# A change to a kernel

A Trainium2 kernel in raw Bass. Each change is traced through the code before it is run; then its result is given, and at the end why.

## The inputs

From the reference program:

~~~python
D_MODEL = 1024
BATCH = 1
SEQ = 1024
DEPTH = 1
D_MIX = D_MODEL
SB_HEAD_DIM = 64
D_SB = D_MIX // 2
SB_HEADS = D_SB // SB_HEAD_DIM
BLOCK_Q = 128
D_LRU = D_MIX // 4
LRU_BLOCKS = 4
LRU_BLOCK = D_LRU // LRU_BLOCKS
LRU_CONV_WIDTH = 4
LRU_C = 8.0
D_CONF = D_MIX // 4
CONF_CONV_WIDTH = 31
D_IN = 3 * D_SB + 2 * D_LRU + 2 * D_CONF
N_GROUPS = 4
EXPERTS_PER_GROUP = 8
N_EXPERTS = N_GROUPS * EXPERTS_PER_GROUP
TOP_K_FINE = 2
D_EXPERT = D_MODEL // 2
MOE_BLOCK = 256
EPS = 1e-6
DEPTH_2 = 2
GRID_W = 64
CTX_LEN = 256
DEEPNORM_ALPHA = (2 * DEPTH_2) ** 0.25
DEEPNORM_BETA = (8 * DEPTH_2) ** -0.25
LN_EPS = 1e-6
N_EVEN = (DEPTH_2 + 1) // 2
N_ODD = DEPTH_2 // 2
GLA_HEADS = 4
GLA_DK = 64
GLA_DV = 128
GLA_QK_W = GLA_HEADS * GLA_DK
GLA_V_W = GLA_HEADS * GLA_DV
GLA_GATE_RANK = 16
GLA_TAU = 16.0
GLA_CHUNK = 64
MLA_HEADS = 8
MLA_NOPE = 64
MLA_ROPE = 32
MLA_V = 64
MLA_Q_RANK = 256
MLA_KV_RANK = 128
MLA_V_W = MLA_HEADS * MLA_V
MLA_SCALE = (MLA_NOPE + MLA_ROPE) ** -0.5
def setup_inputs(seed=0):
    out = dict(first_inputs(seed))
    for name, value in second_inputs(seed + 1).items():
        if name != "x":
            out[name + "_2"] = value
    return out
def setup_inputs(seed=0):
    import zlib
    import numpy as np
    out = dict(_drawn_inputs(seed))
    spreads = {}
    factors = {'k_norm_g': 2.785,
     'lru_ba': 8.0,
     'lru_bx': 6.201,
     'conf_ln_b': 4.255,
     'conf_pw_b': 2.903,
     'ctx_2': 8.0,
     'c_ctx_2': 4.153,
     'ada_b_2': 5.148,
     'gla_b_2': 8.0,
     'gla_norm_g_2': 8.0,
     'mla_q_norm_g_2': 8.0,
     'mla_w_uq_2': 6.905,
     'mla_kv_norm_g_2': 8.0,
     'sgu_b_2': 4.841}
    for name, (base, spread) in spreads.items():
        noise = np.random.default_rng([zlib.crc32(name.encode()), seed]).standard_normal(out[name].shape)
        drawn = base * np.exp(spread * noise) if base else spread * noise
        out[name] = jnp.asarray(drawn.astype(out[name].dtype))
    for name, factor in factors.items():
        out[name] = (out[name] * factor).astype(out[name].dtype)
    return out
~~~

## The kernel

This version passes the check below. Parts that the changes do not touch are left out, as marked.

~~~python
from contextlib import ExitStack
import concourse.bass as bass
from concourse import mybir
F32 = mybir.dt.float32
F32R = mybir.dt.float32r
I32 = mybir.dt.int32
U32 = mybir.dt.uint32
ALU = mybir.AluOpType
ACT = mybir.ActivationFunctionType
AX = mybir.AxisListType.X
ADD, SUB, MUL, MAX, MIN = ALU.add, ALU.subtract, ALU.mult, ALU.max, ALU.min
EPS = 1e-6
class Signal:
    settled = False
    def __init__(self, sem, step):
        self.sem, self.step, self.n, self.count = sem, step, 0, {}
    def up(self, *key):
        self.n += self.step
        assert not Signal.settled or self.count[key] == self.n, (self.sem, key)
        self.count[key] = self.n
        return self.sem, self.step
    def at(self, *key):
        return self.sem, self.count[key] if Signal.settled else self.count.get(key, 0)
class Later:
    def __init__(self, base, stage):
        self.base, self.stage = base, stage
    def up(self, *key):
        return self.base.up(self.stage, *key)
    def at(self, *key):
        return self.base.at(self.stage, *key)
# ... lines 31 to 39 left out
class On:
    def __init__(self, e):
        self.e, self.had = e, {}
    def wait_ge(self, sem, value):
        if value > self.had.get(id(sem), 0):
            self.had[id(sem)] = value
            self.e.wait_ge(sem, value)
# ... lines 47 to 49 left out
class Ring:
    def __init__(self, banks):
        self.banks, self.bank, self.before, self.empty = banks, {}, {}, {}
        self.start()
    def start(self):
        self.at, self.held = {}, {}
    def take(self, key, order):
        n = self.at.get(order, 0)
        self.at[order] = n + 1
        return self.take_bank(key, order[n % len(order)])
    def take_bank(self, key, b):
        self.bank[key] = b
        self.before[key] = self.held.get(b)
        self.held[b] = key
        return self.banks[b]
    def ps(self, *key):
        return self.banks[self.bank[key]]
# ... lines 67 to 70 left out
class Two:
    def __init__(self, hi, lo):
        self.hi, self.lo = hi, lo
T = 1024
NT = 8
# ... lines 76 to 86 left out
def constants():
# ... lines 88 to 91 left out
    parts = {
# ... lines 93 to 124 left out
def build(nc, A, out):
    constants_at = {}
    at = 0
# ... lines 128 to 134 left out
    with ctx:
# ... lines 136 to 140 left out
        PB = Ring([PSM[:, i, :] for i in range(8)])
        banks = PB.banks
# ... lines 143 to 176 left out
        def mm3(p, o, l, r, c, ls, rs, first, last):
            mm(p, o, l.hi[c][:, ls], r.hi[c][:, rs], first, False)
            mm(p, o, l.hi[c][:, ls], r.lo[c][:, rs], False, False)
            return mm(p, o, l.lo[c][:, ls], r.hi[c][:, rs], False, last)
        ALL = (0, 1, 2, 3, 4, 5, 6, 7)
        def take(p, *key, order=ALL):
            ps = PB.take(key, order)
            for count in PB.emptied(*key):
                p.wait_ge(*count)
            return ps
        def take_bank(p, b, *key):
            ps = PB.take_bank(key, b)
            for count in PB.emptied(*key):
                p.wait_ge(*count)
            return ps
# ... lines 192 to 205 left out
        class Pieces:
            def __init__(self, name, pieces, loads):
                self.pieces, self.loads = pieces, loads
                self.hi_done, self.lo_done = sig(name + "_hi"), sig(name + "_lo")
                self.prior, self.free = {}, {}
                slot = {}
                for i, (kb, _, _, _) in enumerate(pieces):
                    self.prior[i] = slot.get(kb)
                    slot[kb] = i
                self.name = name
                self.two = [self.rows(*x) for x in pieces]
            def rows(self, kb, srcs, R, n):
                w = R // 2 * n
                hi, lo = [], []
                for q in range(2):
                    h, l = self.halves(kb, w, q)
                    for r in range(R // 2):
                        hi.append(h[:, r * n:r * n + n])
                        lo.append(l[:, r * n:r * n + n])
                return Two(hi, lo)
# ... lines 226 to 232 left out
            def fetch(self, p, i, *first, found=None):
# ... lines 234 to 238 left out
                for j, (src, o, m) in enumerate(srcs):
                    p.e.dma_start(mem(self.raw(i), [R, n])[:, :, o:o + m], found if src is None else src
                                  ).then_inc(*self.loads[kb].up(self.name, i, j))
# ... lines 242 to 249 left out
            def split_scalar(self, p, i):
                kb, _, R, n = self.pieces[i]
                w = R // 2 * n
                p.wait_ge(*self.landed(i))
                for q in range(2):
                    h, _ = self.halves(kb, w, q)
                    p.e.activation(h, mem(self.raw(i), [R * n])[:, w * q:w * q + w], ACT.Copy).then_inc(*self.hi_done.up(i, q))
            def split_vector(self, p, i):
                kb, _, R, n = self.pieces[i]
                w = R // 2 * n
                p.wait_ge(*self.landed(i))
                for q in range(2):
                    h, l = self.halves(kb, w, q)
                    p.wait_ge(*self.hi_done.at(i, q))
                    p.e.tensor_tensor(l, mem(self.raw(i), [R * n])[:, w * q:w * q + w], h.bitcast(F32), SUB
                                      ).then_inc(*self.lo_done.up(i, q))
# ... lines 266 to 272 left out
        def proj3(p, key, w, col, src, t0, m=128, n=512, order=ALL):
            ps = take(p, *key, order=order)
            for c in range(8):
                last = mm3(p, ps[0:m, 0:n], w, src, c, slice(col, col + m), slice(t0, t0 + n), c == 0, c == 7)
# ... lines 277 to 283 left out
        def bn_row(p, s, i, src, arrived=None):
            if arrived is not None:
                p.wait_ge(*arrived)
            b = bnb[:, 12 * (i % 2):12 * (i % 2) + 12]
            p.e.bn_stats(b[:, 0:6], src[:, 0:512])
# ... lines 289 to 296 stand in the diff
            def all_there(self):
                return self.dve.at("lo", (self.n + self.g - 1) // self.g - 1, self.last)
# ... lines 299 to 305 stand in the diff
                    p.wait_ge(*self.pe.at(j // self.g, self.last))
            def stats_vector(self, p, arrived, q=None):
                for i in self.part(q):
                    for count in arrived(i):
                        p.wait_ge(*count)
                    bn_row(p, self.dve, i, self.get(i))
                self.mean_square_vector(p, q)
            def mean_square_vector(self, p, q=None):
                a, b = self.part(q)[0], self.part(q)[-1] + 1
                p.wait_ge(*self.dve.at("mv", b - 1))
                if not self.center:
                    p.then(p.e.tensor_tensor(sq8[:, a:b], mvv[:, a:b, 0], mvv[:, a:b, 0], MUL), self.dve, "sq", q)
                    p.e.tensor_tensor(sq8[:, a:b], sq8[:, a:b], mvv[:, a:b, 1], ADD).then_inc(*self.dve.up("ms", q))
            def stats_scalar(self, p, q=None):
                a, b = self.part(q)[0], self.part(q)[-1] + 1
                if not self.center:
                    p.wait_ge(*self.dve.at("ms", q))
                    src = sq8[:, a:b]
                else:
                    p.wait_ge(*self.dve.at("mv", b - 1))
                    src = mvv[:, a:b, 1]
                rsqrt(p, rs8[:, a:b], src, 1, self.act, "rs", q).then_inc(*self.act.up("rs", q))
            def center_vector(self, p, q=None):
                a, b = self.part(q)[0], self.part(q)[-1] + 1
                p.wait_ge(*self.act.at("rs", q))
                p.e.scalar_tensor_tensor(nb8[:, a:b], mvv[:, a:b, 0], -1.0, rs8[:, a:b], MUL, MUL).then_inc(*self.dve.up("nb", q))
            def norm_vector(self, p, q=None):
# ... lines 333 to 339 stand in the diff
                    else:
                        o = p.e.tensor_scalar(self.tmp[i], self.get(i), rs8[:, i:i + 1], None, MUL)
                    o.then_inc(*self.dve.up("norm", i))
            def norm_scalar(self, p, q=None):
# ... lines 344 to 350 stand in the diff
                    else:
                        o = p.e.activation(self.tmp[i], self.get(i), ACT.Copy, scale=rs8[:, i:i + 1])
                    o.then_inc(*self.act.up("norm", i))
# ... lines 354 to 356 left out
            def turn_tensor(self, p, half=None, cs=range(8), order=ALL):
                for q, c, m in self.blocks(half, cs):
                    ps = take(p, self.name, q, c, order=order)
                    for j in range(m):
                        i = self.g * q + j
                        p.wait_ge(*(self.dve if i % 2 else self.act).at("norm", i))
                        last = p.e.transpose(ps[:, 128 * j:128 * j + 128], self.tmp[i][:, c::8], cst("ident"))
                    last.then_inc(*self.pe.up(q, c))
            def split_scalar(self, p, half=None, cs=range(8)):
                for q, c, m in self.blocks(half, cs):
                    s_ = slice(128 * self.g * q, 128 * self.g * q + 128 * m)
                    src, h = PB.ps(self.name, q, c)[:, 0:128 * m], self.dst.hi[c][:, s_]
                    p.wait_ge(*self.pe.at(q, c))
# ... lines 370 to 376 stand in the diff
                                   self.act, "mod", q, c)
                        o = p.e.activation(h, src, ACT.Copy)
                    o.then_inc(*self.act.up("hi", q, c))
            def mod_vector(self, p, q, c, m):
                src = PB.ps(self.name, q, c)[:, 0:128 * m]
                p.wait_ge(*self.pe.at(q, c))
                p.e.tensor_scalar(src, src, self.scale[:, c:c + 1], self.shift[:, c:c + 1], MUL, ADD).then_inc(*self.dve.up("mod", q, c))
            def split_vector(self, p, half=None, cs=range(8)):
                p.wait_ge(*self.dve.at("norm", self.part(half)[-1] // 2 * 2 + 1 if self.n > 1 else 0))
# ... lines 386 to 392 stand in the diff
                        o = p.e.scalar_tensor_tensor(l, src, self.scale[:, c:c + 1], h.bitcast(F32), MUL, SUB)
                    else:
                        o = p.e.tensor_tensor(l, src, h.bitcast(F32), SUB)
                    o.then_inc(*self.dve.up("lo", q, c))
                    PB.frees((self.name, q, c), self.dve.at("lo", q, c))
        consts_in, columns_in, gates_in, g1_in = load("consts_in"), load("columns_in"), load("gates_in"), load("g1_in")
        x_in = [load(f"x{i}_in") for i in range(NT)]
        pro_pe, pro_act, pro_dve, pro_pool = sig("pro_pe"), sig("pro_act"), sig("pro_dve"), sig("pro_pool")
        g1, gq, gk = small(8), small(1), small(1)
        rows = mem(150, [256])
# ... lines 403 to 418 left out
        def prologue_pool(p):
# ... lines 420 to 423 left out
            p.e.dma_start(rows[0:31, :], A["conf_dw_w"][0]).then_inc(*columns_in.up("dw"))
            for r, nm in enumerate(("conf_dw_b", "conf_ln_g", "conf_ln_b", "conf_pw_b")):
                p.e.dma_start(rows[31 + r:32 + r, :], A[nm]).then_inc(*columns_in.up(nm))
            p.e.dma_start(rows[35:39, :], A["lru_conv_w"][0]).then_inc(*columns_in.up("cw"))
            for r, nm in enumerate(("lru_conv_b", "lru_ba", "lru_bx", "lru_lambda")):
                p.e.dma_start(rows[39 + r:40 + r, :], A[nm]).then_inc(*columns_in.up(nm))
            p.e.dma_start(rows[43:47, :], A["out_norm_g"][0].rearrange("(m n) -> m n", m=4)).then_inc(*columns_in.up("all"))
# ... lines 431 to 437 left out
        def rows_tensor(p):
# ... lines 439 to 442 left out
            last.then_inc(*pro_pe.up("rows"))
        def rows_vector(p):
            p.wait_ge(*pro_pe.at("rows"))
            p.e.tensor_copy(ct, PB.ps("rows")[:, 0:94]).then_inc(*pro_dve.up("ct"))
# ... lines 447 to 675 left out
        def lru_scalar(p):
# ... lines 677 to 682 left out
            for j in range(2):
# ... lines 684 to 700 left out
                p.e.activation(LA, LA, ACT.Exp, scale=la8[:, j:j + 1]).then_inc(*lru_act.up("a", j))
                yield
                for half in range(2):
# ... lines 704 to 707 left out
                    p.e.activation(t, t, ACT.Ln, scale=2.0).then_inc(*lru_act.up("2t", j, half))
# ... lines 709 to 711 left out
                p.e.activation(LT, LT, ACT.Exp, scale=0.5).then_inc(*lru_act.up("root", j))
# ... lines 713 to 840 left out
        def conf_pool(p):
            p.wait_ge(*pro_pe.at("rows"))
# ... lines 843 to 846 left out
        DV, DVD = mem(96, [NT, 512]), mem(TB, [NT, 512])
# ... lines 848 to 937 left out
        def weighted_tensor(p, s):
# ... lines 939 to 946 left out
            for kb in range(2 * g + 2):
                parts = [(DV, 0, 256)] if kb < 2 * g else [(DVD, 0, 128), (DV, 128, 128)] if kb == 2 * g else [(DVD, 128, 128)]
# ... lines 949 to 1166 left out
        def w_out_vector(p):
# ... lines 1168 to 1176 left out
            for i in range(NT):
                p.wait_ge(*x_in[i].at("again"))
                for q in range(2):
                    s_ = slice(512 * q, 512 * q + 512)
                    p.wait_ge(*wo_pe.at(i, q))
                    p.e.tensor_tensor(X[:, i, s_], PB.ps("wo", i, q), X[:, i, s_], ADD).then_inc(*wo_dve.up("x", i, q))
# ... lines 1183 to 1444 left out
            p.then(p.e.tensor_tensor(o, o, iota, ADD), rt_dve, "at", *key)
            p.then(p.e.tensor_reduce(idx, o, AX, MIN), rt_dve, "first", *key)
# ... lines 1447 to 1451 left out
        def router_vector(p):
# ... lines 1453 to 1518 left out
            for i in range(4):
                s_ = slice(4 * i, 4 * i + 4)
                e.tensor_tensor(SL[:, s_, :], cst("iota").unsqueeze(1).broadcast_to([128, 4, 128]),
                                SLOT[:, s_].unsqueeze(2).broadcast_to([128, 4, 128]), ALU.is_equal).then_inc(*rt_dve.up("in slot", i))
# ... lines 1523 to 1545 left out
            p.then(e.tensor_reduce(SPARE, RIVAL, AX, ADD), rt_dve, "order")
            e.tensor_copy(ORDER, SPARE[:, HEADS:32]).then_inc(*rt_dve.up("experts in order"))
        def table_vector(p):
# ... lines 1549 to 1556 left out
            p.e.tensor_copy(TROW, ROW).then_inc(*rt_dve.up("rows"))
# ... lines 1558 to 1630 left out
        def experts_sync(p):
            first = {0: [ada_pe.at(9), h2_rest_out.at(7), n2_pe.at("t", 1, 7)], 1: [ada_pe.at(10)], 2: [ada_pe.at(11)], 3: [ada_pe.at(8)], 4: [n2_pe.at("logits", 1)], 5: [n2_pe.at("logits", 1), ada_out.at(3)], 6: [ada_pe.at(7)]}
            whose = {r: r for r in range(HEADS)}
            for i in range(len(pieces)):
# ... lines 1635 to 1644 left out
                if i == len(pieces) // 2:
                    p.wait_ge(*rt_dve.at("rows"))
# ... lines 1647 to 1657 left out
        def scatter(p, n):
            k = n % 2
            p.wait_ge(*rt_dve.at("rows"))
# ... lines 1661 to 1691 left out
        def turn_tensor(p, n):
            k = n % 2
            p.wait_ge(*rows_in[k].at(n))
            for q in range(2):
                ps = take_bank(p, q, "x", n, q)
                for c in range(4):
                    last = p.e.transpose(ps[:, 128 * c:128 * c + 128], XGB[k][:, 4 * q + c::8], cst("ident"))
                last.then_inc(*moe_pe.up("x", n, q))
# ... lines 1700 to 1752 left out
        def ahead(mine):
# ... lines 1754 to 1894 left out
        def overflow_sync(p):
            for b in range(NOV):
# ... lines 1897 to 1899 left out
                for v, (nm, c, n) in enumerate((GW, UW, DW)):
                    p.e.dma_start(OVW[v], A[nm][0, bass.ds(expert, 1)].rearrange("a (p c) n -> p (a c) n", c=c)
                                  if not isinstance(p.e, Still) else None).then_inc(*ov_w[v].up(b))
# ... lines 1903 to 1956 left out
        def overflow_scalar(p):
            for b in range(NOV):
# ... lines 1959 to 1962 left out
                p.e.activation(SGB[k], banks[2], ACT.Silu).then_inc(*ov_act.up("silu", b))
# ... lines 1964 to 1966 left out
                p.e.activation(HTB[k], banks[4].rearrange("p (a b) -> p a b", a=4), ACT.Copy).then_inc(*ov_act.up("h", b))
# ... lines 1968 to 1970 left out
                p.e.activation(YBE[k][:, 512:1024], banks[6], ACT.Copy).then_inc(*ov_act.up("y", b))
        def overflow_vector(p):
            for b in range(NOV):
# ... lines 1974 to 1984 left out
                p.e.tensor_tensor(HDB[k], banks[3], SGB[k], MUL).then_inc(*ov_dve.up("hd", b))
# ... lines 1986 to 1988 left out
                p.e.tensor_copy(YBE[k][:, 0:512], banks[5]).then_inc(*ov_dve.up("y", b))
# ... lines 1990 to 2025 left out
        LK, GG = mem(142, [1280]), mem(147, [4, 1024])
# ... lines 2027 to 2073 left out
        def context_stats_vector(p):
            nC.stats_vector(p, lambda i: [ctx_in.at()])
            p.wait_ge(*mods_in.at("l1", 1))
            for key in SCL:
                p.e.tensor_scalar(SCL[key], SCL[key], 1.0, None, ADD).then_inc(*ev_dve.up("scale", key))
        def context_norm_scalar(p):
# ... lines 2080 to 2082 left out
            p.wait_ge(*ev_dve.at("scale", "l1"))
        def context_vector(p):
            p.wait_ge(*ev_dve.at("scale", "l1"))
# ... lines 2086 to 2156 left out
        def by_channels(p, who, name, j, m, ctx_too, beside, steps=1):
            for src, nrm, t0, o, n in tiles(name, ctx_too):
                ps, dst = PB.ps(name, j, o)[0:m, 0:n], even_dst(name, j, o, n)
# ... lines 2160 to 2172 left out
        def values_by_chunks(p, tiles_, w, nrm, group, order, then=None):
# ... lines 2174 to 2286 left out
        STG = [mem(96, [512]), mem(98, [512])]
# ... lines 2288 to 2356 left out
        def fill_scalar(p):
            for n in range(2 * len(FILLS) + 2):
                if n and n % 2 == 0:
# ... lines 2360 to 2362 left out
                    if name == "gg":
# ... lines 2364 to 2367 left out
                        dst = GG[:, j, o - 256:o + 256]
                    else:
                        if f >= 10:
                            p.wait_ge(*mg_out[f % 2].at(f - 2))
                        dst = STG[f % 2]
                    p.e.activation(dst, PB.ps(name, j, o), ACT.Copy).then_inc(*ev_act.up(name, j, o))
# ... lines 2374 to 2452 left out
        def factors_scalar(p, u):
# ... lines 2454 to 2458 left out
            p.e.activation(QM, E1[:, 256:1280], ACT.Exp, scale=1.0 / 16).then_inc(*gl_act.up("qm", u))
            p.wait_ge(*gl_act.at("qm", u))
            p.e.activation(KM, E1[:, 256:1280], ACT.Exp, scale=-1.0 / 16).then_inc(*gl_act.up("km", u))
        def keys_scalar(p, u):
            p.wait_ge(*gl_dve.at("kd", u, 0))
            p.wait_ge(*gl_dve.at("kd", u, 1))
            p.e.activation(KD, KD, ACT.Exp, scale=1.0 / 16).then_inc(*gl_act.up("kd", u))
        def queries_scalar(p, u):
# ... lines 2467 to 2472 left out
            p.e.activation(QE, GB[:, 256:1280], ACT.Exp, scale=1.0 / 16).then_inc(*gl_act.up("qe", u))
# ... lines 2474 to 2477 left out
        def differences_vector(p, u):
            k = u % 2
            end, ce = ((63, 255), (0, 0))[k]
# ... lines 2481 to 2942 left out
        STEPS = [(hp, half, i) for hp in range(4) for half in range(2) for i in range(10)]
# ... lines 2944 to 3086 left out
        HI_Y = {60: 0, 61: 1, 62: 2, 63: 3, 64: 4, 65: 5, 67: 6}
        HI_W = {69: 0, 71: 1}
# ... lines 3089 to 3126 left out
        def sums_tensor(p, t):
# ... lines 3128 to 3131 left out
            end = t == len(STEPS) - 1
            p.wait_ge(*ml_pool.at(t - 1 if end else t))
# ... lines 3134 to 3139 left out
        def latent_scalar(p):
            p.wait_ge(*up_pe.at("mv", 9))
            for t in range(len(STEPS) + 6):
                if t < 80:
                    for hd in range(2):
# ... lines 3145 to 3148 left out
                        p.e.activation(PT[t % 4][:, hd, :], PB.ps("s", t, hd), ACT.Exp, scale=SCALE).then_inc(*ml_act.up("e", t, hd))
# ... lines 3150 to 3154 left out
                if 0 <= t - 5 < 80 and STEPS[t - 5][2] == 9:
# ... lines 3156 to 3161 left out
                    p.e.activation(RSUM, RSUM, ACT.Exp, scale=-1.0).then_inc(*ml_act.up("r", hp, half))
# ... lines 3163 to 3175 left out
        def latent_pool(p):
            up_done(p)
            for t, (hp, half, i) in enumerate(STEPS[:-1]):
                if i % 5:
# ... lines 3180 to 3184 left out
                    if i % 5 == 1:
                        if g == 15:
                            p.wait_ge(*ml_dve.at("y", 2, 1))
                        elif g >= 2:
# ... lines 3189 to 3191 left out
                        p.wait_ge(*ml_pool.at(t - 1))
                        a = sums
# ... lines 3194 to 3201 stand in the diff
                self.pe, self.act, self.dve, self.pool = sig(name + "_pe"), sig(name + "_act"), sig(name + "_dve"), sig(name + "_pool")
                self.w_in = [load(name + f"_w{n}_in") for n in range(len(loads))]
                self.rows_in = [load(name + "_gate_in"), load(name + "_ln_g_in"), load(name + "_ln_b_in")]
            def weights_sync(self, p, order=(0, 1)):
                for q in order:
                    a, b = self.loads[q]
                    p.e.dma_start(self.W[:, a:b, :], self.wv[:, a:b, :]).then_inc(*self.w_in[q].up())
            def weights_there(self, p, j):
                for (a, b), arrived in zip(self.loads, self.w_in):
# ... lines 3211 to 3218 left out
            def hi_y(self, p, j):
                p.e.activation(self.parts[0].hi[j], self.tile(j), ACT.Copy).then_inc(*self.act.up("y", j))
            def hi_w(self, p, j):
                self.weights_there(p, j)
                p.e.activation(self.parts[1].hi[j], self.W[:, j, :], ACT.Copy).then_inc(*self.act.up("w", j))
# ... lines 3224 to 3232 left out
            def split_scalar(self, p):
                self.before(p)
                for j in range(8):
                    if j not in self.made[0]:
                        self.hi_y(p, j)
                for j in range(8):
                    if j not in self.made[1]:
                        self.hi_w(p, j)
            def split_vector(self, p):
                self.before(p)
                for j in range(8):
                    if j not in self.made[0]:
                        self.lo_y(p, j)
# ... lines 3246 to 3258 stand in the diff
                                last = mm3(p, ps[:, :], y, w, j, slice(128 * i, 128 * i + 128), slice(512 * q, 512 * q + 512),
# ... lines 3260 to 3265 stand in the diff
                    rsqrt(p, rs8[:, i:i + 1], mvv[:, i, 1:2], 1, self.act, i).then_inc(*self.act.up("r", i))
                    p.wait_ge(*self.dve.at("nb", i))
                    p.wait_ge(*self.act.at("r", i))
                    for s_ in self.columns(i):
                        p.e.activation(self.x(i)[:, s_], self.x(i)[:, s_], ACT.Identity, scale=rs8[:, i:i + 1], bias=nb8[:, i:i + 1]
                                       ).then_inc(*self.act.up("x", i, s_.start))
                    beside(i)
            def columns(self, i):
                return [slice(0, 512), slice(512, 1024)] if i == NT - 1 else [slice(0, 1024)]
            def vector(self, p, beside=lambda i: None):
                self.before(p)
                p.wait_ge(*self.rows_in[0].at())
                for i in range(NT):
                    p.wait_ge(*self.arrived(i))
                    for q in range(2):
                        s_ = slice(512 * q, 512 * q + 512)
# ... lines 3282 to 3284 left out
                        p.then(p.e.tensor_tensor(self.tmps[q], PB.ps("post", self.layer, i, q), self.G[:, s_], MUL), self.dve, "t", i, q)
                        PB.frees(("post", self.layer, i, q), self.dve.at("t", i, q))
                        p.e.scalar_tensor_tensor(self.x(i)[:, s_], self.x(i)[:, s_], float(4 ** 0.25), self.tmps[q], MUL, ADD
                                                 ).then_inc(*self.dve.up("x", i, q))
                    p.wait_ge(*self.dve.at("x", i, 1))
                    bn_row(p, self.dve, i, self.x(i))
# ... lines 3291 to 3299 stand in the diff
                    p.e.tensor_tensor(x, x, self.P2[:, s_], ADD).then_inc(*s.up("rows", i, s_.start))
            def pool_rows(self, p):
                for q in range(1, 3):
# ... lines 3303 to 3317 stand in the diff
            p.wait_ge(*ml_pe.at("sum", 79))
            gla_done(p)
        post0 = Post("post0", 0, "even_w_out_2", mem(48, [8, 1024]), (112, 116, 122), [mem(163, [512]), mem(165, [512])],
# ... lines 3321 to 3328 stand in the diff
        FA = [mem(186 + 2 * j, [511]) for j in range(2)]
        ALT, FALT, A256, E512 = mem(182, [4, 2]), mem(182.25, [2, 4]), mem(182.75, [4]), mem(183, [4])
# ... lines 3331 to 3333 left out
        x3d = nc.dram_tensor("x3d", [NT, 128, D], F32).ap()
        dft = [A["k_dft"][part].rearrange("(t p) k -> p t k", p=128) for part in range(2)]
        WD = Pieces("odd_w", wide(OS[0], OS[1], w_d, 1536) +
                    [piece(OS[(i + 2) % 3], w_d, c) for i, c in enumerate((0, 256, 1024, 1280, 2048, 2304, 512, 768))] +
                    [(OS[(part + 10) % 3], [(dft[part], 0, 256)], 4, 256) for part in range(2)], slot_in)
        DFC, SGUB, SGW, SGT = mem(192, [256]), mem(193, [512]), mem(195, [4, 128]), mem(197, [4, 128])
        SGX = [mem(176, [512]), mem(178, [512])]
# ... lines 3341 to 3364 stand in the diff
            p.e.dma_start(SGUB, A["sgu_b_2"].rearrange("a g t -> a (g t)").broadcast_to([128, 512])).then_inc(*sgub_in.up())
            p.e.dma_start(SGW, A["sgu_w_2"][0].rearrange("g t s -> t g s")).then_inc(*sgw_in.up())
            for i in range(2, 12):
                WD.fetch(p, i)
# ... lines 3369 to 3371 left out
            for i in range(NT):
                p.wait_ge(*x_in[i].at("kept again"))
                p.e.dma_start(post1.x(i), x3d[i]).then_inc(*x_in[i].up("x3"))
                if i == 0:
# ... lines 3376 to 3382 stand in the diff
                        p.wait_ge(*WD.lo_done.at(c // 4, c // 2 % 2))
                    p.wait_ge(*nO.dve.at("lo", half, c))
                    for i in range(4 * half, 4 * half + 4):
                        ps = PB.ps("v", 1, i) if c else take(p, "v", 1, i, order=VALUE)
# ... lines 3387 to 3395 stand in the diff
                last = p.e.transpose(ps[:, 128 * g_:128 * g_ + 128], SGW[:, g_, :], cst("ident"))
            last.then_inc(*od_pe.up("sgw"))
            for i in range(2):
                WD.frees(i, od_pe.at("v", 7))
            for n, (name, j0) in enumerate(CHANNELS):
                p.wait_ge(*WD.lo_done.at(2 + n, 1))
                for j, half in JH:
                    proj3(p, (name, j0 + j, half), WD.two[2 + n], 128 * j, HO, 512 * half).then_inc(*od_pe.up(name, j0 + j, half))
                WD.frees(2 + n, od_pe.at(name, j0 + 1, 1))
# ... lines 3405 to 3408 left out
            for i in range(4):
                for part, F in enumerate((FE, FO)):
# ... lines 3411 to 3414 left out
                    last.then_inc(*od_pe.up("ab", i, part))
# ... lines 3416 to 3418 left out
            for g_ in range(4):
                for part in range(2):
                    ps = take(p, "dft", g_, part)
                    p.wait_ge(*WD.lo_done.at(10 + part, 1))
                    for i in range(4):
                        n, s_ = 2 * i + part, slice(256 * (i // 2), 256 * (i // 2) + 256)
                        last = mm3(p, ps[:, s_], Two([AB.hi[n]], [AB.lo[n]]), Two([WD.two[10 + part].hi[i]], [WD.two[10 + part].lo[i]]), 0,
                                   slice(128 * g_, 128 * g_ + 128), slice(0, 256), i % 2 == 0, i % 2 == 1)
                    last.then_inc(*od_pe.up("dft", g_, part))
            for part in range(2):
                WD.frees(10 + part, od_pe.at("dft", 3, part))
        def spatial_tensor(p):
            p.wait_ge(*od_dve.at("vn"))
            p.wait_ge(*od_act.at("sgt"))
            for g_ in range(4):
                for half in range(2):
                    ps = take(p, "sv", g_, half)
                    for q in range(4):
                        i = 4 * half + q
# ... lines 3438 to 3454 stand in the diff
                if i == 3:
                    WD.split_scalar(p, 2)
# ... lines 3457 to 3459 left out
            for n, (name, j0) in enumerate(CHANNELS):
# ... lines 3461 to 3463 left out
                for j, half in JH:
                    if name != "f":
# ... lines 3466 to 3469 left out
                        dst = UT[:, j0 + j, half_of(half)] if name == "u" else FGT[:, j0 + j, half_of(half)] if name == "fg" else SGX[k % 2]
# ... lines 3471 to 3483 left out
            for i in range(4):
                for part in range(2):
                    p.wait_ge(*od_pe.at("ab", i, part))
                    p.e.activation(AB.hi[2 * i + part], PB.ps("ab", i, part), ACT.Copy).then_inc(*od_act.up("ab", i, part))
# ... lines 3488 to 3491 left out
            for g_ in range(4):
                p.wait_ge(*od_dve.at("yf", g_))
                if g_ == 3:
                    p.wait_ge(*od_pe.at("dft", 3, 1))
# ... lines 3496 to 3536 stand in the diff
            WD.split_vector(p, 2)
# ... lines 3538 to 3543 left out
            for n, (name, j0) in enumerate(CHANNELS):
# ... lines 3545 to 3551 left out
                for j, half in JH:
                    k = 2 * (j0 + j) + half
                    if name == "f" and half:
                        p.wait_ge(*od_pe.at("f", j0 + j, 1))
                        ahead, back = PB.ps("f", j0 + j, 0)[:, 1:512], PB.ps("f", j0 + j, 1)[:, 511:0:-1]
                        p.e.tensor_copy(FE[:, j0 + j, 0:1], PB.ps("f", j0 + j, 0)[:, 0:1])
                        p.e.tensor_copy(E512[:, j0 + j:j0 + j + 1], PB.ps("f", j0 + j, 1)[:, 0:1])
                        p.e.tensor_copy(FA[j], ahead).then_inc(*od_dve.up("fc", j0 + j))
# ... lines 3560 to 3585 left out
            for i in range(4):
                for part in range(2):
                    p.wait_ge(*od_act.at("ab", i, part))
                    p.e.tensor_tensor(AB.lo[2 * i + part], PB.ps("ab", i, part), AB.hi[2 * i + part].bitcast(F32), SUB
                                      ).then_inc(*od_dve.up("ab", i, part))
# ... lines 3591 to 3603 left out
        def fold_vector(p):
            for n, F in enumerate((FE, FO)):
                ahead, back = F[:, :, 1:256], F[:, :, 511:256:-1]
# ... lines 3607 to 3614 left out
                p.then(p.e.tensor_tensor(ahead, ahead, back, (ADD, SUB)[n]), od_dve, "ahead", n)
# ... lines 3616 to 3657 left out
        def out_sync(p):
            for i in range(NT):
                for s_ in post1.columns(i):
                    p.wait_ge(*post1.done(i, s_))
                    p.e.dma_start(od[:, i, s_], post1.x(i)[:, s_]).then_inc(*out_done.up(i, s_.start))
# ... lines 3663 to 3684 left out
        def tensor(e):
# ... lines 3686 to 3697 left out
            overflow(p, "tensor", overflow_tensor)
            even_tensor(p, latents_tensor(p))
# ... lines 3700 to 3706 stand in the diff
            p = On(e)
            norm1_scalar(p)
# ... lines 3709 to 3791 left out
~~~

## The check

Each version is built for the chip and then run in the instruction-level simulator with its race detector on. The run must end, and the outputs must be finite and agree with the reference within bounds. A version can fail by a data race, a semaphore race, a deadlock, NaN or inf, wrong values, a read of memory that it has not written, or a refusal by the build. The simulator fills memory that was never written with NaN and refuses most reads of bytes that still belong to an earlier tile.

## Change 1, to the kernel above

~~~diff
--- before.py
+++ after.py
@@ -289,8 +289,8 @@
             p.then(p.e.bn_stats(b[:, 6:12], src[:, 512:1024]), s, "bn", i)
             p.e.bn_aggr(mvv[:, i, :], b).then_inc(*s.up("mv", i))
         class Turned:
-            def __init__(self, name, n, get, center, dst, scale, shift, at=range(112, 144, 4), g=4, last=7, mods=1):
-                self.g, self.last, self.mods, self.at = g, last, mods, list(at)
+            def __init__(self, name, n, get, center, dst, scale, shift, at=range(112, 144, 4), g=4, last=7, mods=1, by_scalar=()):
+                self.g, self.last, self.mods, self.at, self.by_scalar = g, last, mods, list(at), by_scalar
                 self.n, self.get, self.center, self.dst, self.scale, self.shift, self.name = n, get, center, dst, scale, shift, name
                 self.tmp = [mem(at[i], [D]) for i in range(n)]
                 self.pe, self.act, self.dve = sig(name + "_turned"), sig(name + "_act"), sig(name + "_dve")
@@ -299,7 +299,11 @@
             def half_there(self, q):
                 return self.dve.at("lo", q, 7)
             def part(self, q):
+                if isinstance(q, tuple):
+                    return q
                 return range(self.n) if q is None else range(self.g * q, min(self.g * q + self.g, self.n))
+            def by_vector(self, q, c):
+                return c % 2 and self.mods and (q, c) not in self.by_scalar
             def place_free(self, p, i):
                 j = self.at.index(self.at[i])
                 if j < i:
@@ -333,7 +337,7 @@
                 if self.center:
                     p.wait_ge(*self.dve.at("nb", q))
                 p.wait_ge(*self.act.at("rs", q))
-                for i in self.part(q)[1::2]:
+                for i in [i for i in self.part(q) if i % 2]:
                     self.place_free(p, i)
                     if self.center:
                         o = p.e.tensor_scalar(self.tmp[i], self.get(i), rs8[:, i:i + 1], nb8[:, i:i + 1], MUL, ADD)
@@ -344,7 +348,7 @@
                 if self.center:
                     p.wait_ge(*self.dve.at("nb", q))
                 p.wait_ge(*self.act.at("rs", q))
-                for i in self.part(q)[0::2]:
+                for i in [i for i in self.part(q) if i % 2 == 0]:
                     self.place_free(p, i)
                     if self.center:
                         o = p.e.activation(self.tmp[i], self.get(i), ACT.Identity, scale=rs8[:, i:i + 1], bias=nb8[:, i:i + 1])
@@ -370,7 +374,7 @@
                     if self.shift is None:
                         o = p.e.activation(h, src, ACT.Copy, scale=self.scale[:, c:c + 1])
                     else:
-                        if c % 2 and self.mods:
+                        if self.by_vector(q, c):
                             p.wait_ge(*self.dve.at("mod", q, c))
                         else:
                             p.then(p.e.activation(src, src, ACT.Identity, scale=self.scale[:, c:c + 1], bias=self.shift[:, c:c + 1]),
@@ -386,7 +390,7 @@
                 for q, c, m in self.blocks(half, cs):
                     s_ = slice(128 * self.g * q, 128 * self.g * q + 128 * m)
                     src, h, l = PB.ps(self.name, q, c)[:, 0:128 * m], self.dst.hi[c][:, s_], self.dst.lo[c][:, s_]
-                    if self.shift is not None and c % 2 and self.mods:
+                    if self.shift is not None and self.by_vector(q, c):
                         self.mod_vector(p, q, c, m)
                     p.wait_ge(*self.act.at("hi", q, c))
                     if self.shift is None:
@@ -3194,8 +3198,8 @@
                     p.e.tensor_tensor(sums, a, PT[t % 4], ADD).then_inc(*ml_pool.up(t))
         class Post:
             def __init__(self, name, layer, w_dram, W, at, tmps, tile, arrived, before, parts, x=lambda i: X[:, i, :],
-                         loads=((0, 4), (4, 8)), made=((), ())):
-                self.parts, self.x, self.loads, self.made = parts, x, loads, made
+                         loads=((0, 4), (4, 8)), made=((), ()), shared=False):
+                self.parts, self.x, self.loads, self.made, self.shared = parts, x, loads, made, shared
                 self.layer, self.W, self.tmps, self.tile, self.arrived, self.before = layer, W, tmps, tile, arrived, before
                 self.wv = A[w_dram][0].rearrange("(j p) n -> p j n", p=128)
                 self.G, self.P1, self.P2 = [mem(kb, [1024]) for kb in at]
@@ -3246,13 +3250,13 @@
                 for j in range(8):
                     if j not in self.made[1]:
                         self.lo_w(p, j)
-            def tensor3(self, p, order=(tuple(range(8)),), lead=0):
+            def tensor3(self, p, order=(tuple(range(8)),), lead=0, end=NT, banks=ALL):
                 y, w = self.parts
                 both = sum(order, ())
-                for tiles_, groups in ((range(lead), order), (range(lead, NT), (both,))):
+                for tiles_, groups in ((range(lead), order), (range(lead, end), (both,))):
                     for i, n, js in [(i, 0, groups[0]) for i in tiles_] + [(i, 1, groups[1]) for i in tiles_ if len(groups) == 2]:
                         for q in range(2):
-                            ps = PB.ps("post", self.layer, i, q) if n else take(p, "post", self.layer, i, q)
+                            ps = PB.ps("post", self.layer, i, q) if n else take(p, "post", self.layer, i, q, order=banks)
                             for j in js:
                                 p.wait_ge(*self.dve.at("y", j))
                                 p.wait_ge(*self.dve.at("w", j))
@@ -3260,6 +3264,20 @@
                                            j == both[0], j == both[-1])
                             if n == len(groups) - 1:
                                 last.then_inc(*self.pe.up(i, q))
+            def rounds3(self, p, tiles_, groups, banks, amid):
+                y, w = self.parts
+                for n, js in enumerate(groups):
+                    for k, i in enumerate(tiles_):
+                        for q in range(2):
+                            ps = PB.ps("post", self.layer, i, q) if n else take_bank(p, banks[2 * k + q], "post", self.layer, i, q)
+                            for j in js:
+                                last = mm3(p, ps[:, :], y, w, j, slice(128 * i, 128 * i + 128), slice(512 * q, 512 * q + 512),
+                                           j == groups[0][0], j == groups[-1][-1])
+                            if n:
+                                last.then_inc(*self.pe.up(i, q))
+                    if n == 0:
+                        last.then_inc(*self.pe.up("first round"))
+                        amid(p)
             def scalar(self, p, beside=lambda i: None):
                 for i in range(NT):
                     p.wait_ge(*self.dve.at("mv", i))
@@ -3291,9 +3309,10 @@
                     p.wait_ge(*self.act.at("r", i))
                     p.e.scalar_tensor_tensor(nb8[:, i:i + 1], mvv[:, i, 0:1], -1.0, rs8[:, i:i + 1], MUL, MUL).then_inc(*self.dve.up("nb", i))
                     beside(i)
-                self.last_rows(p)
-            def rows(self, p, s, i):
-                for s_ in self.columns(i):
+                if not self.shared:
+                    self.last_rows(p)
+            def rows(self, p, s, i, columns=None):
+                for s_ in columns or self.columns(i):
                     x = self.x(i)[:, s_]
                     p.wait_ge(*self.act.at("x", i, s_.start))
                     p.then(p.e.tensor_tensor(x, x, self.P1[:, s_], MUL), s, "g", i, s_.start)
@@ -3303,15 +3322,17 @@
                     p.wait_ge(*self.rows_in[q].at())
                 for i in range(NT - 1):
                     self.rows(p, self.pool, i)
+                if self.shared:
+                    self.rows(p, self.pool, NT - 1, self.columns(NT - 1)[:1])
             def last_rows(self, p):
                 for q in range(1, 3):
                     p.wait_ge(*self.rows_in[q].at())
-                self.rows(p, self.dve, NT - 1)
+                self.rows(p, self.dve, NT - 1, self.columns(NT - 1)[self.shared:])
             def done(self, i, s_):
-                return (self.pool if i < NT - 1 else self.dve).at("rows", i, s_.start)
-            def all_done(self, p):
-                p.wait_ge(*self.done(NT - 2, slice(0, 1024)))
-                p.wait_ge(*self.done(NT - 1, slice(512, 1024)))
+                return (self.pool if i < NT - 1 or self.shared and s_.start == 0 else self.dve).at("rows", i, s_.start)
+            def row_done(self, p, i):
+                for s_ in self.columns(i):
+                    p.wait_ge(*self.done(i, s_))
         def latent_done(p):
             p.wait_ge(*ml_dve.at("y", 3, 1))
             p.wait_ge(*ml_pe.at("pv", 79))
@@ -3321,8 +3342,8 @@
                      lambda j: YG[:, j, :] if j < 4 else YM[:, j - 4, :], lambda i: x_in[i].at("x2"), latent_done,
                      (Two([rounded(80 + 4 * j, 1024) for j in range(8)], [rounded(147 + 4 * j if j < 4 else 16 + 4 * j, 1024) for j in range(8)]),
                       Two([rounded(kb, 1024) for kb in (176, 180, 126, 130, 134, 138, 167, 171)], [rounded(48 + 4 * j, 1024) for j in range(8)])),
-                     loads=((0, 4), (4, 6), (6, 8)), made=(tuple(HI_Y.values()), tuple(HI_W.values())))
-        OS = (64, 80, 96)
+                     loads=((0, 4), (4, 6), (6, 8)), made=(tuple(HI_Y.values()), tuple(HI_W.values())), shared=True)
+        OS = (64, 96, 80)
         FGT, UT, VT = mem(128, [4, 1024]), mem(144, [4, 1024]), mem(160, [8, 512])
         FT = FGT
         FE, FO = mem(112, [4, 512]), mem(120, [4, 512])
@@ -3341,24 +3362,21 @@
         VST, VMV, VR, VN = mem(184, [32, 6]), mem(185, [32, 2]), mem(185.5, [32]), mem(185.75, [32])
         HO, AB = two_rows(32, 0, T), two_rows(32, 48, 512)
         nO = Turned("odd_norm", NT, lambda i: X[:, i, :], True, HO, SCL["l1"], SH["l1"],
-                    at=(184, 188, 192, 196, 128, 132, 136, 140))
-        TURN, VALUE = (0, 1), (4, 5, 6, 7, 2, 3)
+                    at=(184, 188, 192, 196, 128, 132, 136, 140), by_scalar=[(0, c) for c in (1, 3, 5, 7)])
+        AHEAD, LATE, TURN, VALUE = (0, 1, 2, 3), (4, 5, 6, 7), (4, 5), (0, 1, 2, 3, 6, 7)
         dfc_in, sgub_in, sgw_in = load("dfc_in"), load("sgub_in"), load("sgw_in")
         od_pe, od_act, od_dve = [Later(x, "odd") for x in (ml_pe, ml_act, ml_dve)]
         JH = [(j, half) for j in range(2) for half in range(2)]
         CHANNELS = [("f", 0), ("f", 2), ("u", 0), ("u", 2), ("gate", 0), ("gate", 2), ("fg", 0), ("fg", 2)]
         def half_of(t):
             return slice(512 * t, 512 * t + 512)
-        def post0_done(p):
-            p.wait_ge(*post0.pe.at(7, 1))
-            post0.all_done(p)
         def odd_sync(p):
             for i in range(NT):
                 if i == 6:
-                    p.wait_ge(*post0.pe.at(7, 1))
+                    p.wait_ge(*post0.pe.at("first round"))
                     for k in range(2):
                         WD.fetch(p, k)
-                p.wait_ge(*post0.done(i, post0.columns(i)[-1]))
+                post0.row_done(p, i)
                 p.e.dma_start(x3d[i], X[:, i, :]).then_inc(*x_in[i].up("kept again"))
             p.wait_ge(*nO.pe.at(0, 7))
             p.e.dma_start(DFC, A["k_small"][:, NC - 256:NC]).then_inc(*dfc_in.up())
@@ -3376,7 +3394,6 @@
                     post1.rows_sync(p)
         def odd_tensor(p):
             w = joined(WD.two[0], WD.two[1])
-            nO.turn_tensor(p, 0, range(4), order=TURN)
             for half in range(2):
                 for c in range(8):
                     if half == 0 and c % 2 == 0:
@@ -3387,9 +3404,9 @@
                         last = mm3(p, ps[:, :], HO, w, c, slice(128 * i, 128 * i + 128), slice(0, 512), c == 0, c == 7)
                         if c == 7:
                             last.then_inc(*od_pe.up("v", i))
-                    ahead = half + (c + 4) // 8
-                    if ahead < 2:
-                        nO.turn_tensor(p, ahead, range((c + 4) % 8, (c + 4) % 8 + 1), order=TURN)
+                    ahead = c + 4 if half == 0 and c < 4 else c + 2
+                    if half + ahead // 8 < 2 and (half or c not in (4, 5)):
+                        nO.turn_tensor(p, half + ahead // 8, range(ahead % 8, ahead % 8 + 1), order=TURN)
             ps = take(p, "sgw", order=TURN)
             p.wait_ge(*sgw_in.at())
             for g_ in range(4):
@@ -3438,17 +3455,15 @@
                         last = mm(p, ps[:, 128 * q:128 * q + 128], VT[:, i, 128 * g_:128 * g_ + 128], SGT[:, g_, :], True, True)
                     last.then_inc(*od_pe.up("sv", g_, half))
         def odd_scalar(p):
-            nO.split_scalar(p, 0, range(1, 2))
-            WD.split_scalar(p, 0)
-            nO.split_scalar(p, 0, range(2, 4))
-            nO.stats_scalar(p, 1)
-            WD.split_scalar(p, 1)
-            nO.norm_scalar(p, 1)
-            nO.split_scalar(p, 0, range(4, 8))
-            nO.split_scalar(p, 1, range(4))
+            nO.split_scalar(p, 0, range(6, 7))
+            nO.stats_scalar(p, (6,))
+            nO.norm_scalar(p, (6,))
+            nO.split_scalar(p, 0, range(7, 8))
+            nO.stats_scalar(p, (7,))
+            nO.split_scalar(p, 1, range(2))
             for i in range(8):
                 if i == 4:
-                    nO.split_scalar(p, 1, range(4, 8))
+                    nO.split_scalar(p, 1, range(2, 8))
                 p.wait_ge(*od_pe.at("v", i))
                 p.e.activation(VT[:, i, :], PB.ps("v", 1, i), ACT.Gelu).then_inc(*od_act.up("v", i))
                 PB.frees(("v", 1, i), od_act.at("v", i))
@@ -3496,41 +3511,57 @@
                 post1.hi_y(p, g_)
         def beside_post0_scalar(p):
             def beside(i):
-                if i == 5:
+                if i == 4:
                     nO.stats_scalar(p, 0)
+                    nO.norm_scalar(p, 0)
+                elif i == 5:
+                    nO.split_scalar(p, 0, range(2))
+                    WD.split_scalar(p, 0)
+                    nO.split_scalar(p, 0, range(2, 4))
+                    WD.split_scalar(p, 1)
+                    nO.stats_scalar(p, (4, 5))
                 elif i == 6:
-                    nO.norm_scalar(p, 0)
-                    nO.split_scalar(p, 0, range(1))
+                    p.wait_ge(*post0.pe.at(7, 1))
+                    nO.norm_scalar(p, (4, 5))
+                    nO.split_scalar(p, 0, range(4, 6))
             return beside
         def beside_post0_vector(p):
             def beside(i):
-                if i >= 2:
-                    odd_row_vector(p, i - 2)
-                if i == 6:
+                if i in (1, 2, 3, 4, 5):
+                    odd_row_vector(p, i - 1)
+                if i == 4:
                     nO.center_vector(p, 0)
                     nO.norm_vector(p, 0)
-                elif i == 7:
+                elif i == 5:
+                    odd_lo_vector(p, 0, 2)
+                    odd_row_vector(p, 5)
+                    WD.split_vector(p, 0)
+                elif i == 6:
+                    odd_lo_vector(p, 2, 4)
+                    WD.split_vector(p, 1)
                     p.wait_ge(*post0.pe.at(7, 1))
-                    odd_lo_vector(p, 0, 2)
-                    WD.split_vector(p, 0)
-                    odd_lo_vector(p, 2, 4)
+                    nO.center_vector(p, (4, 5))
+                    nO.norm_vector(p, (4, 5))
+                    odd_lo_vector(p, 4, 5)
             return beside
         def odd_row_vector(p, i):
-            p.wait_ge(*post0.done(i, post0.columns(i)[-1]))
+            post0.row_done(p, i)
             bn_row(p, nO.dve, i, X[:, i, :])
         def odd_lo_vector(p, c0, c1):
             for c in range(c0, c1):
                 p.wait_ge(*x_in[c].at("kept again"))
+                p.wait_ge(*(nO.dve if c % 2 else nO.act).at("norm", c))
                 nO.split_vector(p, 0, range(c, c + 1))
         def odd_vector(p):
-            post0_done(p)
-            for i in (6, 7):
-                odd_row_vector(p, i)
-            WD.split_vector(p, 1)
-            nO.center_vector(p, 1)
-            nO.norm_vector(p, 1)
-            p.wait_ge(*nO.act.at("norm", 6))
-            odd_lo_vector(p, 4, 8)
+            odd_lo_vector(p, 5, 6)
+            odd_row_vector(p, 6)
+            post0.last_rows(p)
+            nO.center_vector(p, (6,))
+            odd_row_vector(p, 7)
+            odd_lo_vector(p, 6, 7)
+            nO.center_vector(p, (7,))
+            nO.norm_vector(p, (7,))
+            odd_lo_vector(p, 7, 8)
             nO.split_vector(p, 1)
             p.wait_ge(*nO.pe.at(1, 7))
             p.then(p.e.memset(FO[:, :, 0:1], 0.0), od_dve, "fo0")
@@ -3700,7 +3731,8 @@
             gla_tensor(p)
             up_tensor(p)
             latent_tensor(p)
-            post0.tensor3(p)
+            post0.tensor3(p, end=6, banks=AHEAD)
+            post0.rounds3(p, (6, 7), ((4, 5, 6, 7), (0, 1, 2, 3)), LATE, lambda p: nO.turn_tensor(p, 0, range(4), order=AHEAD))
             odd_tensor(p)
             post1.tensor3(p, ((4, 5, 6, 7), (0, 1, 2, 3)), 3)
         def scalar(e):
~~~

### Trace

1. Hunks in order.
 - `Turned` gains `by_scalar`, tuple-valued `part`, and `by_vector`. The norm loops now select by parity of i, and both split loops use `by_vector`.
 - `Post` gains `shared`. `tensor3` gains `end` and `banks`, and new `rounds3` runs two rounds over j with `amid` between them. The last tile's rows are divided between Pool (columns 0:512) and Vector (512:1024). `all_done` becomes `row_done`.
 - `OS` becomes (64, 96, 80). `TURN` is (4, 5) and `VALUE` is (0,1,2,3,6,7).
 - `odd_sync`, `odd_tensor`, `odd_scalar`, both `beside` functions and `odd_vector` are rescheduled. `tensor` calls the split post0.

2. post0 on PE.
 - `end=6, banks=AHEAD` makes 12 takes, all in banks 0..3, two to a tile.
 - `rounds3` puts (6,0),(6,1),(7,0),(7,1) in banks 4..7 through `take_bank`, which waits on `emptied`.
 - Round one has j = 4..7 with the first flag at j=4. Round two has j = 0..3 with the last flag at j=3, and no first flag.
 - Could the transposes between the rounds clear bits of the open sums? They also take from AHEAD, so they use banks 0..3. The Trainium skill's PSUM page limits the clear to the written bank, so banks 4..7 keep their partial sums.
 - `rounds3` has no operand waits, but `tensor3` already waited for every y and w on the same engine.

3. What is free after the first round?
 - y.lo[4..7] is at 32..48 (`16 + 4 * j`), w.lo[4..7] at 64..80, and y.hi[4..7] at 96..112.
 - The new `OS` puts pieces 0 and 1 at 64 and 96. Their fetch follows `post0.pe.at("first round")`. Slot 80 holds y.hi[0..3], still needed in round two; piece 2 goes there only after `nO.pe.at(0, 7)`, which PE issues after round two. The swap is therefore needed, and it fits.
 - From the AB and HO sizes, HO.hi is taken as 32..64 and HO.lo as 0..32; `two_rows` is left out. HO.hi[0..3] lands on y.lo[4..7]. The scalar writes wait for `nO.pe.at(0, c)`, transposes issued after round one. HO.hi[4..7] lands on w.lo[0..3], and those transposes follow round two. The tensor page gives program-order completion for matmuls, which closes both.

4. Temporaries.
 - tmp[0..3] is 184..200, above w.hi[1], which ends at 184.
 - tmp[4] and tmp[5] (128..136) overlap w.hi at 126..138. Both engines execute `p.wait_ge(*post0.pe.at(7, 1))` before `norm (4, 5)`. tmp[6] and tmp[7] (136..144) are written later on those engines.

5. Does every new key have a producer?
 - "rs" and "nb" exist for 0, (4,5), (6,), (7,).
 - Scalar norms 0,2,4,6. Vector norms 1,3,5, and 7 through `norm_vector(p, (7,))`. A missing `norm_vector((6,))` would be an empty loop.
 - Slice `a:b` for (4,5) is 4:6, for (6,) it is 6:7.
 - rows (7,0) comes from Pool and (7,512) from Vector; `[True:]` gives the second column slice. `done` names the same pair. Each signal still has one incrementing engine.

6. Shared mvv, rs8, nb8.
 - nO overwrites `mvv[:, i]` only after `row_done(i)`. That follows Pool or Vector rows, which follow ACT x(i), which follows post0's rsqrt and nb of i.
 - nO writes rs8[4:6] in scalar beside(5), after x(5) waited for nb 5. `center_vector` then waits for that rs before touching nb8.
 - bnb parity: nO row 4 is followed by post0 row 6 on the same half. The wait on post0's later dve increment, with the strict Vector FIFO, covers the earlier read and leaves no stale input.

7. HO.lo[c] lies on X[c]. `odd_lo_vector` waits for "kept again" of c and now for norm c on its engine. Bn readers of X[c] precede on Vector. For c=7: row 7, norm 7, then lo 7. Good. `split_vector(1)` comes after all eight.

8. Run the queues for a cycle.
 - Vector beside(4): row 3, center 0, norms 1,3. Scalar beside(4): stats 0, norms 0,2. PE then turns (0,0..3), needing t(4,*) and t(5,*), issued before vector beside(5).
 - Scalar beside(5): hi 0,1, WD 0, hi 2,3, WD 1, stats (4,5). Vector beside(5): row 4, lo 0,1, row 5, lo of WD 0. Row 4 depends on Pool after x(4), and row 5 on Pool after x(5). Stats (4,5) gets mv 5 before any later wait in Vector matters.
 - Sync passes row_done(5) and the first round before fetching pieces 0 and 1. No loop.
 - Vector beside(6): lo 2,3, WD 1, center (4,5), norm 5, lo 4. PE at c=0 takes banks 0..3 after lo 0..3, then turns (0,4) in bank 4 after t(6,0). Scalar splits 4 and 5, which releases lo 4.

9. Middle and end of `odd_tensor`.
 - Half 0, c=0..3 turns (0,4..7) in banks 4,5,4,5. c=4,5 skip, c=6 turns (1,0), c=7 turns (1,1). Half 1, c=0..5 turns (1,2..7), and c=6,7 give half 2 and stop. All sixteen blocks appear once.
 - Turn (0,6) needs lo 4, from vector beside(6). Turn (0,7) needs lo 5, the first call of `odd_vector`.
 - Scalar hi 6 then stats (6,); Vector row 6, last_rows, center (6,), row 7, lo 6. Scalar norm 6 gets nb (6,). hi 7 needs PE c=3, which needs only lo 3 and lo 5. Then stats (7,), center 7, norm 7, lo 7.
 - Turn (1,0) needs norms 4..7, none of which depends on it.
 - Half 1 takes v 4..7 in banks 6,7,0,1. Banks 6,7 were freed by t(7,*), and banks 0,1 by Gelu of v 0,1, which Scalar reaches after hi (1,0),(1,1). Mod (1,1) comes from Vector's `split_vector(1)` after lo (1,0).
 - Scalar then handles v 2,3, WD 2 (fetched after pe (0,7)) and hi (1,2..7). This closes without a cycle.

10. Does `by_scalar` lose or duplicate a modulation? Both engines call the same `by_vector`: for half 0 every c is modulated on Scalar, and for half 1 odd c is modulated on Vector. Exactly one modulation each.

11. Later effects.
 - FE and FO overlay G, P1 and P2. Vector's FO memset comes after `row_done(7)`, which covers Pool's read of P2.
 - The ALL counter loses 16 takes, a multiple of 8, so later banks do not move.
 - dft pieces 10 and 11 trade slots 96 and 80, but both are released by dft (3,1). Remaining callers of `all_done` or `post0_done` could only be in left-out lines.

12. Weighing: no printed line shows a fault. The riskiest new access is scalar writing HO.hi[0..3] over y.lo[4..7] while round two runs. It is closed by the group order `((4, 5, 6, 7), (0, 1, 2, 3))` together with the wait `self.pe.at(q, c)`. The forecast is that the version passes, with the remaining doubt in unseen address and guard lines.

Verdict before the run: it passes the check (chance of passing: 82 in 100).

### Result

The version passed the check. It also gave the right result on a Trainium2 chip.

## Why change 1 passed

A near version deadlocked:

~~~text
DeadlockException: Deadlock detected!
simulate(): machine quiescent with 52 timeline(s) still parked — deadlock:
  core 0 I-14109: parked on SemWait { wait: SyncWait { sync_type: semaphore, id: 240, ant_name: Some("odd_norm_turned"), wait_mode: sem_ge_imm, wait_value: Some(11), wait_reg: None }, receive_overhead_ns: 8 }
  core 0 I-17505: parked on SemWait { wait: SyncWait { sync_type: semaphore, id: 241, ant_name: Some("odd_norm_act"), wait_mode: sem_ge_imm, wait_value: Some(33), wait_reg: None }, receive_overhead_ns: 7 }
[cut]
~~~

From that version to this one:

~~~diff
--- before.py
+++ after.py
@@ -3461,8 +3461,8 @@
             nO.split_scalar(p, 0, range(7, 8))
             nO.stats_scalar(p, (7,))
-            nO.split_scalar(p, 1, range(4))
+            nO.split_scalar(p, 1, range(2))
             for i in range(8):
                 if i == 4:
-                    nO.split_scalar(p, 1, range(4, 8))
+                    nO.split_scalar(p, 1, range(2, 8))
                 p.wait_ge(*od_pe.at("v", i))
                 p.e.activation(VT[:, i, :], PB.ps("v", 1, i), ACT.Gelu).then_inc(*od_act.up("v", i))
~~~

The easiest place to break is the order between Scalar's second-half splits and its Gelu calls.

`VALUE` is `(0, 1, 2, 3, 6, 7)`. Values 0..3 take banks 0..3, 4 and 5 take 6 and 7, and 6 and 7 need 0 and 1 back, freed by `PB.frees(("v", 1, i), od_act.at("v", i))` for i = 0 and 1. The lookahead is now `c + 2`, so only blocks (1,0) and (1,1) are turned before half 1. Block (1,2) is turned after the c = 0 products of values 4..7. `nO.split_scalar(p, 1, range(2))` asks Scalar for just the two available blocks before Gelu 0.

The near version's `range(4)` closes a cycle: Scalar waits for turn (1,2), PE for bank 0, and bank 0 for Gelu 0 behind that wait. The message fits: `odd_norm_turned` at 11 is eight first-half turns plus (1,0), (1,1), (1,2). `odd_norm_act` at 33 is likely Vector waiting for hi (1,2): 8 from four rsqrt calls if each raises it twice (helper left out), 4 norms, 16 in half 0, then 5. The bank rule comes from the code. Before the change, a lookahead of four turned (1,0)..(1,3) ahead of half 1, which made `range(4)` safe.

The trace in hindsight. The forecast was right. Step 9 decided it: it lists the sixteen turns, gives values 6 and 7 banks 0 and 1, and says these are freed by Gelu 0 and 1, "which Scalar reaches after hi (1,0),(1,1)". That is exactly the cycle the near version closed. 

Step 3 rested on the left-out `two_rows` for the place of HO, and step 11 left open other callers of `all_done` and `post0_done`. The pass settles both for the simulator, and the right chip result agrees. Step 12 named the HO.hi write as riskiest; the near run shows the slimmer margin was the split count of step 9.

To carry over. When a change shortens the lookahead of transposes or reassigns PSUM banks, list the blocks PE issues before its first take that needs a bank back, and check that the engine freeing that bank waits for no later block first.
